# A change to a kernel

A Trainium2 kernel in Tile. Each change is traced through the code before it is run; then its result is given, and at the end why.

## The inputs

From the reference program:

~~~python
D_MODEL = 1024
BATCH = 1
SEQ = 256
DEPTH = 2
GRID_W = 64
ROPE_THETA = 10000.0
Q_BLOCK = 128
EPS = 1e-6
GQA_HEADS = 8
GQA_KV_HEADS = 2
GQA_GROUP = GQA_HEADS // GQA_KV_HEADS
GQA_HEAD_DIM = D_MODEL // 16
GQA_Q_W = GQA_HEADS * GQA_HEAD_DIM
GQA_KV_W = GQA_KV_HEADS * GQA_HEAD_DIM
MLA_HEADS = 8
MLA_NOPE_DIM = D_MODEL // 16
MLA_ROPE_DIM = D_MODEL // 32
MLA_V_DIM = D_MODEL // 16
MLA_QK_DIM = MLA_NOPE_DIM + MLA_ROPE_DIM
MLA_Q_RANK = (3 * D_MODEL) // 8
MLA_KV_RANK = D_MODEL // 4
MLA_OUT_W = MLA_HEADS * MLA_V_DIM
D_FF = 4 * D_MODEL
SPLIT_SIZES = (GQA_Q_W, GQA_KV_W, GQA_KV_W, MLA_Q_RANK, MLA_KV_RANK, MLA_ROPE_DIM, 2 * D_MODEL)
IN_W = sum(SPLIT_SIZES)
SPLIT_POINTS = [int(v) for v in np.cumsum(SPLIT_SIZES)[:-1]]
CHUNK = 64
RET_HEADS = 4
RET_DK = 64
RET_DV = 64
RET_THETA = 10000.0
DIFF_HEADS = 4
DIFF_DK = 64
DIFF_DV = 2 * DIFF_DK
ROPE_THETA_2 = 500000.0
ROPE_DIMS = DIFF_DK // 4
GLA_HEADS = 4
GLA_DK = 32
GLA_DV = 64
GLA_RANK = 16
N_GROUPS = 8
def setup_inputs(seed=0):
    out = dict(first_inputs(seed))
    for name, value in second_inputs(seed + 1).items():
        if name != "x":
            out[name + "_2"] = value
    return out
def setup_inputs(seed=0):
    import zlib
    import numpy as np
    out = dict(_drawn_inputs(seed))
    spreads = {}
    factors = {'b_mod_2': 2.992,
     'norm1_g_2': 8.0,
     'norm2_g_2': 5.113,
     'ret_norm_g_2': 8.0,
     'diff_q_g_2': 8.0,
     'diff_k_g_2': 8.0,
     'lam_q1_2': 8.0,
     'lam_k1_2': 8.0,
     'lam_q2_2': 8.0,
     'lam_k2_2': 8.0,
     'diff_sub_g_2': 8.0,
     'gla_w_a2_2': 3.653,
     'gla_b_a_2': 8.0,
     'gla_norm_g_2': 8.0,
     'router_b_2': 3.259}
    for name, (base, spread) in spreads.items():
        noise = np.random.default_rng([zlib.crc32(name.encode()), seed]).standard_normal(out[name].shape)
        drawn = base * np.exp(spread * noise) if base else spread * noise
        out[name] = jnp.asarray(drawn.astype(out[name].dtype))
    for name, factor in factors.items():
        out[name] = (out[name] * factor).astype(out[name].dtype)
    return out
~~~

## The kernel

This version passes the check below. Parts that the changes do not touch are left out, as marked.

~~~python
import math
from contextlib import ExitStack
import numpy as np
import concourse.bass as bass
import concourse.tile as tile
from concourse import mybir
from concourse._compat import with_exitstack
F = mybir.dt.float32
R = mybir.dt.float32r
BF = mybir.dt.bfloat16
I32 = mybir.dt.int32
U8 = mybir.dt.uint8
AF = mybir.ActivationFunctionType
OP = mybir.AluOpType
AX = mybir.AxisListType
PSUM = bass.MemoryType.PSUM
# ... lines 17 to 41 left out
    row = np.repeat(np.arange(rows, dtype=np.float32), 64)
# ... lines 43 to 53 left out
def constants():
# ... lines 55 to 80 left out
        same = (i[:, None] // blk) == (i[None, :] // blk)
# ... lines 82 to 88 left out
    hm = (i[:, None] // 32) == np.arange(4)[None, :]
    b2.add("hmask", hm)
# ... lines 91 to 97 left out
    m8 = _f32(np.stack(masks, 1)).reshape(128, -1)
    return np.concatenate(b.parts, 1), np.concatenate(b2.parts, 1), m8, b.cols, b2.cols
# ... lines 100 to 116 left out
def build(ctx, tc, I, out, cols, cols2, dbg=None):
# ... lines 118 to 125 left out
    def bank():
        return ps.tile([128, 512], F, name="bank", tag="bank", bufs=8)
    def mm(o, a, b, start, stop=False):
        pe.matmul(o, a, b, start=start, stop=stop, skip_group_check=True)
    def warm(n):
        p = bank()
        for _ in range(n):
# ... lines 133 to 135 left out
    def t2(shape=(128, 512), dt=F, name="t2"):
        return wk.tile(list(shape), dt, name=name, tag="t2", bufs=NT2)
# ... lines 138 to 143 left out
    tiles, when = {}, {}
# ... lines 145 to 147 left out
    both = []
    def pump():
        while st["issued"] < len(stream) and st["live"] + max(st["work"], st["reserve"]) < NSLOT:
# ... lines 151 to 154 left out
            if split == "turns":
                both.append((t, src))
                if len(both) == 2:
                    for ks, c in [(slice(a, a + TK), slice(0, n)) for a in range(0, k, TK)] if k == 8 else [
                            (slice(0, k), slice(0, 512)), *[(slice(a, a + KQ), slice(512, n)) for a in range(0, k, KQ)]]:
# ... lines 160 to 169 left out
    def done(name):
        tiles.pop(name)
# ... lines 172 to 189 left out
    def drain():
        while pieces:
            pieces.pop(0)()
    gt = {}
    def plan():
        late = []
        for name, _, k, n, split in stream:
# ... lines 197 to 201 left out
            elif split and split != "turns":
                for kk, c0, c1 in split:
                    grans.append((name, kk, c0, c1))
    def ahead(limit):
        while gst["next"] < min(limit, len(grans)):
# ... lines 207 to 213 left out
            act.activation(hi[:, :n], src, AF.Copy)
# ... lines 215 to 220 left out
    def low_part():
        if low:
            a, b, c, _ = low.pop(0)
            dve.tensor_tensor(a, b, c, op=OP.subtract)
    def gran(name, kk, c0):
# ... lines 226 to 231 left out
        if pieces:
            pieces.pop(0)()
            if not st["ffn"]:
                return gt.pop(i)
# ... lines 236 to 240 left out
        return gt.pop(i)
# ... lines 242 to 251 left out
    def chan_part(name, kk, c0, c1, bh, bl, k, banks, start, stop):
        wh, wl = gran(name, kk, c0)
        for c in range((c1 - c0) // 128):
            o = banks[c // 2][:, (c % 2) * 256:(c % 2) * 256 + 256]
            s = start and c % 2 == 0
            sl = slice(c * 128, (c + 1) * 128)
# ... lines 258 to 311 left out
    def turn_mod(back):
        for l in range(DEPTH):
# ... lines 314 to 319 left out
            act.activation(row, p[:16, :128], AF.Copy)
# ... lines 321 to 343 left out
    def rstd(ss, n, late=False):
# ... lines 345 to 354 left out
        for _ in range(3):
# ... lines 356 to 359 left out
    def diag(col, eng=None):
        d = wk.tile([128, 128], F, name="dg", tag="dg", bufs=6)
        (eng or dve).tensor_scalar(d, ident, col, None, op0=OP.mult)
        return d
    def to_pair(hi, lo, src, scale=None):
        if scale is None:
            act.activation(hi, src, AF.Copy)
            dve.tensor_tensor(lo, src, hi.bitcast(F), op=OP.subtract)
        else:
            act.activation(hi, src, AF.Copy, scale=scale)
            dve.scalar_tensor_tensor(lo, src, scale, hi.bitcast(F), op0=OP.mult, op1=OP.subtract)
    def norm_t(*a, **kw):
        for _ in norm_steps(*a, **kw):
            pass
    def norm_steps(src, dg, n, hi, lo, A, B=None):
        for k0 in range(0, n, 2):
# ... lines 376 to 395 left out
            for k, h in hs:
                act.activation(hi[:, k], h, AF.Copy)
                (pool if k % 2 else dve).tensor_tensor(lo[:, k], h, hi[:, k].bitcast(F), op=OP.subtract)
            yield
    def x_stats(steps=False):
# ... lines 401 to 408 left out
        if steps:
# ... lines 410 to 415 left out
    def x_hat(dst):
        r = x_stats()
        ahead(gst["use"] + NSPLIT)
        for h in range(2):
            for t in range(2):
                sl = slice(h * 512, (h + 1) * 512)
                if t:
                    dve.tensor_scalar(dst[:, t, sl], x[:, t, sl], r[:, t:t + 1], None, op0=OP.mult)
                else:
                    act.activation(dst[:, t, sl], x[:, t, sl], AF.Copy, scale=r[:, t:t + 1])
# ... lines 426 to 430 left out
        row = wk.tile([128, 256], F, name="trow", tag="brow", bufs=1)
        dve.tensor_copy(row, p[:, :256])
        return row
    def bcast_row(col):
        r = wk.tile([128, D], F, name="brow", tag="brow", bufs=1)
        for h in range(2):
# ... lines 437 to 440 left out
            if h:
                act.activation(r[:, 512:], p, AF.Copy)
# ... lines 443 to 445 left out
    class Post:
# ... lines 447 to 455 left out
        def add(self, sq=None):
# ... lines 457 to 463 left out
            for h in range(2):
                for t in range(2):
                    sl = slice(h * 512, (h + 1) * 512)
                    dve.scalar_tensor_tensor(x[:, t, sl], self.ag[h, t], r[:, t:t + 1], x[:, t, sl], op0=OP.mult, op1=OP.add)
    def next_norm(steps, n=2):
        for _ in range(n):
            next(steps)
        def before(k):
            if 1 <= k <= 4 - n:
                next(steps)
# ... lines 474 to 476 left out
    def mod_tail(keep=0):
        while len(mod_late) > keep:
            l, s, acc = mod_late.pop(0)
# ... lines 480 to 483 left out
    def mod_ops():
        while True:
# ... lines 486 to 490 left out
            l, s = mod_q.pop(0)
# ... lines 492 to 562 left out
    def soft_norm(P, su):
# ... lines 564 to 566 left out
        act.activation(P[:, 1], P[:, 1], AF.Copy, scale=r[:, 1:2])
        return P
    def attention(n, qk, heads_of, pair, vsrc, fill):
        Sb, PD, PT, full_, PS, cnt = {}, {}, {}, [], {}, {}
        for i in range(n + 4):
            if i < n:
                Sb[i] = qk(i)
            for h in full_:
                s = t2((128, 2, 256), name="PTs")
                src = PT.pop(h).rearrange("p (k q) -> p k q", k=2)
                if (h + h // 4) % 2:
                    act.activation(s, src, AF.Copy)
# ... lines 579 to 583 left out
            if 0 <= i - 1 < n:
                PD[i - 1] = soft(Sb.pop(i - 1))
            if 0 <= i - 2 < n:
                PD[i - 2] = soft_norm(*PD[i - 2])
            fill(i)
            for h in sorted(PS):
                if h % 2 == 0 and h + 1 in PS:
# ... lines 591 to 594 left out
                    PS.pop(h), PS.pop(h + 1)
# ... lines 596 to 599 left out
            P = PD.pop(u)
            for j, (h, t) in enumerate(heads_of(u)):
# ... lines 602 to 610 left out
    def first_layer(l):
# ... lines 612 to 618 left out
        if l == 0:
            stats.pop(0)()
        before = next_norm(norm_steps(x_chunk, None, 8, uh, ul, V(l, "pre_mix_g") if l else put_col(st["first"])), 2 if l else 1)
# ... lines 622 to 633 left out
        for i, a, b in IN_TILES:
            if i == 0:
                CT = slot("CT", [128, 2, 5, 256], R)
            o = [bank() for _ in range(2)]
# ... lines 638 to 653 left out
            for t in range(2):
                act.activation(Z[:, t, a:b], o[t][:, :b - a], AF.Copy, scale=rx[0][:, t:t + 1])
# ... lines 656 to 669 left out
        def rope_a():
# ... lines 671 to 675 left out
            for _ in range(ROPE_WAIT):
# ... lines 677 to 706 left out
        ok = [[bank() for _ in range(2)] for _ in range(2)]
# ... lines 708 to 712 left out
        for t in range(2):
            for h in range(2):
                kv = ok[t][h].rearrange("p (h e) -> p h e", e=128)
                act.activation(kb4[:, t, h * 4:h * 4 + 4, 0:64], kv[:, :, 0:64], AF.Copy, scale=r4[:, 2 + t:3 + t])
                act.activation(vb4[:, t, h * 4:h * 4 + 4, :], kv[:, :, 64:128], AF.Copy, scale=r4[:, 2 + t:3 + t])
        oq = [[bank() for _ in range(2)] for _ in range(2)]
# ... lines 719 to 723 left out
        for t in range(2):
            for h in range(2):
                act.activation(qb[:, t, h * 384:(h + 1) * 384], oq[t][h][:, :384], AF.Copy, scale=r4[:, t:t + 1])
# ... lines 727 to 750 left out
        def gate(g):
            o = [bank() for _ in range(2)]
# ... lines 753 to 769 left out
        for _ in gate(0):
            pass
        last = gate(1)
        for _ in range(6):
            next(last)
        for _ in ra_:
# ... lines 776 to 780 left out
        for t in range(2):
# ... lines 782 to 784 left out
            act.activation(qT[:, :, t * 128:(t + 1) * 128], p.rearrange("p (a q) -> p a q", a=4), AF.Copy, scale=0.125)
# ... lines 786 to 790 left out
        for _ in last:
# ... lines 792 to 797 left out
        def lat_t(h):
# ... lines 799 to 804 left out
            if h % 2:
                act.activation(A2[h][:96], src, AF.Copy)
            else:
                dve.tensor_copy(A2[h][:96], src)
        def scores(u):
# ... lines 810 to 813 left out
            else:
                a = A2.pop(u - 8)
# ... lines 816 to 822 left out
        def beside():
# ... lines 824 to 827 left out
            for g in range(2):
                o = [bank() for _ in range(2)]
# ... lines 830 to 848 left out
        def fill(i):
            if FILL_MOD[0] < i < FILL_MOD[1]:
                next(mod_gen)
            for _ in range(BESIDE[i]):
                next(bs_)
# ... lines 854 to 857 left out
        attention(16, scores, heads_of, lambda h: (Y[:, h // 8 * 2, h % 8 // 2], Y[:, h // 8 * 2 + 1, h % 8 // 2]), vsrc, fill)
# ... lines 859 to 861 left out
        for g in range(2):
# ... lines 863 to 866 left out
            def merge(o, c):
# ... lines 868 to 871 left out
                return [lambda: dve.scalar_tensor_tensor(tb, G[:, 8 + c:10 + c], 1.0, o, op0=OP.add, op1=OP.mult),
                        lambda: pool.tensor_tensor(tb, TA[:, c:c + 2], tb, op=OP.add),
                        lambda: act.activation(hi, tb, AF.Copy, scale=0.5), low]
# ... lines 875 to 877 left out
        for _ in range(2):
            pieces.pop(0)()
# ... lines 880 to 903 left out
        before = next_norm(norm_steps(x_chunk, None, 8, uh, ul, V(l, "pre_ffn_g")))
        H = slot("H", [128, 2, 2, 4, 256], R)
        def up(j):
            nm = "up%d_%d" % (l, j)
            o = [bank() for _ in range(2)]
# ... lines 909 to 913 left out
            def evac(b):
                hh = t2(name="hh")
                hi, lo = (H[:, j % 2, q, b * 2:b * 2 + 2] for q in range(2))
                return [lambda: act.activation(hh, o[b], AF.Relu), lambda: act.activation(hh, hh, AF.Square),
                        lambda: act.activation(hi, hh, AF.Copy),
# ... lines 919 to 931 left out
        acc = [[bank() for _ in range(2)] for _ in range(2)]
# ... lines 933 to 963 left out
    BD_DVE = (0, 1, 3, 5)
# ... lines 965 to 968 left out
    def tables():
# ... lines 970 to 1007 left out
        for ct, sn, a, w in ((cosR, sinR, 0, 32), (cosD, sinD, 32, 8)):
            for h in range(2):
                dve.tensor_copy(ct[:, :, h * w:(h + 1) * w], k3[:, :, a:a + w])
                dve.tensor_scalar(sn[:, :, h * w:(h + 1) * w], u3[:, :, a:a + w], 1.0 if h else -1.0, None, op0=OP.mult)
                yield
        for l in range(DEPTH):
            li = 0.8 - 0.6 * math.exp(-0.3 * l)
            pr, sm, ex = t2((128, 2, 64), name="pr"), small(2), small(2)
            for i, (a, b) in enumerate((("lam_q1_2", "lam_k1_2"), ("lam_q2_2", "lam_k2_2"))):
                dve.tensor_tensor(pr[:, i], RW(l, a), RW(l, b), op=OP.mult)
            dve.tensor_reduce(sm, pr, axis=AX.X, op=OP.add)
            act.activation(ex, sm, AF.Exp)
            dve.tensor_tensor(neglam[l], ex[:, 1:2], ex[:, 0:1], op=OP.subtract)
            dve.tensor_scalar(neglam[l], neglam[l], -li, None, op0=OP.add)
            yield
            dve.tensor_scalar(gsub[l], RW(l, "diff_sub_g_2"), 1.0 - li, None, op0=OP.mult)
            for nm in ("ret_norm_g_2", "gla_norm_g_2"):
                dve.tensor_scalar(RW(l, nm), RW(l, nm), 0.5, None, op0=OP.mult)
    def stream_second(l):
        w = kp(I["w_in_2"][l])
        add("H%d" % l, w[:, :, 3072:3344], 8, 272, full(8, 272))
        add("G%d" % l, w[:, :, 2560:3072], 8, 512, full(8, 512))
        for nm, a in (("D1", 1024), ("D2", 1536), ("D3", 2048), ("R1", 0), ("R2", 512)):
            add("%s_%d" % (nm, l), w[:, :, a:a + 512], 8, 512, full(8, 512))
        for h in range(2):
            add("out%d_%d" % (l, h), kp(I["w_out_2"][l])[:, :, h * 512:(h + 1) * 512], 8, 512, "out")
        for i in range(NE // 2):
            for nm, src, k, n in (("g", I["w_gate_2"], 8, 512), ("u", I["w_up_2"], 8, 512), ("d", I["w_down_2"], 4, 1024)):
                for e in (2 * i, 2 * i + 1):
                    rows = "o (k p) n -> p (o k) n" if nm == "d" and i == NE // 2 - 1 else "o (p k) n -> p (o k) n"
                    def of(e=e, nm=nm, src=src, rows=rows):
                        if e < FIXED:
                            return src[l, e:e + 1].rearrange(rows, p=128)
                        if nm == "g":
                            who[l, e] = nc.sync.value_load(listed[l][0][0:1, e - FIXED:e - FIXED + 1], min_val=0, max_val=NE - 1)
                        return src[l, bass.ds(who[l, e], 1)].rearrange(rows, p=128)
                    add("e%s%d_%d" % (nm, l, e), of, k, n, "turns" if nm in TURNS and i == NE // 2 - 1 else None)
    listed, who = {}, {}
    def head_norm(src, g, e, gate, dest, over=None):
        y, hold = t2((128, g, e), name="y"), {}
        def squares():
            sq, ss = t2((128, g * e), name="sq"), small(g)
            act.activation(sq, src, AF.Square)
            dve.tensor_reduce(ss, sq.rearrange("p (g e) -> p g e", e=e), axis=AX.X, op=OP.add)
            if over is None:
                hold["r"] = rstd(ss, e)
                return
            ee, r = small(g), small(g)
            pool.tensor_tensor(ee, over, over, op=OP.mult)
            pool.tensor_scalar(ee, ee, EPS, None, op0=OP.mult)
            pool.tensor_scalar(r, ss, 1.0 / e, None, op0=OP.mult)
            pool.tensor_tensor(r, r, ee, op=OP.add)
            pool.tensor_tensor(r, r, mhalf[:, :g], op=OP.pow)
            hold["r"] = r
        def norm():
            dve.tensor_tensor(y, src.rearrange("p (g e) -> p g e", e=e), hold["r"][:, :, None].to_broadcast([128, g, e]), op=OP.mult)
        def gated():
            if len(gate.shape) == 2:
                dve.tensor_tensor(dest, y.rearrange("p (t g) e -> p t (g e)", t=2), gate.rearrange("p (t c) -> p t c", t=2), op=OP.mult)
            else:
                dve.tensor_tensor(dest.rearrange("p t (g e) -> p t g e", e=e), y.rearrange("p (t g) e -> p t g e", t=2), gate, op=OP.mult)
        return [squares, norm, gated]
    def silu_gate(src, gain, dest):
        th = t2((128, 512), name="th")
        def second():
            dve.scalar_tensor_tensor(th, th, 1.0, src, op0=OP.add, op1=OP.mult)
            pool.tensor_tensor(dest.rearrange("p (g e) -> p g e", e=64), th.rearrange("p (g e) -> p g e", e=64),
                               gain[:, None, :].to_broadcast([128, 8, 64]), op=OP.mult)
        return [lambda: act.activation(th, src, AF.Tanh, scale=0.5), second]
    def second_mix(l):
        reserve(6)
        ms = lambda i: modc[l][:, i * 8:i * 8 + 8]
        c2 = slot("c2", [128, C2W + 224 + 1536 + 128])
        act.dma_start(c2[:, :C2W], I["cst2"])
        m8 = c2[:, C2W:C2W + 224].bitcast(U8)[:, :7 * 128].rearrange("p (v s) -> p v s", v=7)
        def K2(name):
            a, b = cols2[name]
            return c2[:, a:b]
        decay = K2("decay").rearrange("p (h t) -> p h t", h=4)
        GB = slot("GB", [128, 4096])
# ... lines 1088 to 1094 stand in the diff
        QK = DA[:, 0:2048].rearrange("p (s t e) -> p s t e", s=2, t=2)
        dv = DA[:, 2048:3072].rearrange("p (t e) -> p t e", t=2)
        dqT = DA[:, 3072:4096].rearrange("p (h q) -> p h q", h=4)
        a1 = small(8)
        dve.scalar_tensor_tensor(a1, ms(1), 1.0, V(l, "norm1_g_2"), op0=OP.add, op1=OP.mult)
        HT = slot("HT", [128, 2, 8, 256], R)
        hh, hl = HT[:, 0], HT[:, 1]
        before = next_norm(norm_steps(x_hat(DA[:, :2048].rearrange("p (t e) -> p t e", t=2)), None, 8, hh, hl, a1, ms(0)))
        oa, ob = bank(), bank()
        for k in range(8):
            before(k)
            wh, wl = gran("H%d" % l, k, 0)
            mm(oa[:, :256], wh[:, 0:128], hh[:, k], k == 0)
            mm(oa[:, :256], wh[:, 0:128], hl[:, k], False)
            mm(oa[:, :256], wl[:, 0:128], hh[:, k], False, k == 7)
            for t in range(2):
                q = slice(t * 128, (t + 1) * 128)
                mm3(ob[:, t * 256:(t + 1) * 256], hh[:, k, q], hl[:, k, q], wh[:, 16:272], wl[:, 16:272], k == 0 and t == 0, k == 7)
        done("H%d" % l)
        ahead(gst["use"] + 2)
        gaT = t2((16, 256), name="gaT")
        dve.tensor_copy(gaT, oa[:16, :256])
        act.activation(gr, ob, AF.Copy)
        rg_ = c2[:, C2W + 1760:].rearrange("p (s c t e) -> p s c t e", s=2, c=2, t=2)
        gcol = [small(1), small(1)]
        for s_, nm in enumerate(("diff_q_g_2", "diff_k_g_2")):
            g16 = RW(l, nm)
            pool.tensor_tensor(rg_[:, s_, 0], cosD, g16[:, None, 0:16].to_broadcast([128, 2, 16]), op=OP.mult)
            for a, b in ((0, 8), (8, 0)):
                pool.tensor_tensor(rg_[:, s_, 1, :, a:a + 8], sinD[:, :, a:a + 8], g16[:, None, b:b + 8].to_broadcast([128, 2, 8]), op=OP.mult)
            pool.tensor_scalar(gcol[s_], V(l, nm), 1.0, K2("norot"), op0=OP.subtract, op1=OP.mult)
            pool.tensor_scalar(gcol[s_], gcol[s_], 1.0, 1.0 if s_ else 0.125, op0=OP.add, op1=OP.mult)
        pool.tensor_copy(m8, GB[:, 2560:2560 + 896].rearrange("p (v s) -> p v s", v=7))
        oa, ob = bank(), bank()
        for k in range(8):
            wh, wl = gran("G%d" % l, k, 0)
            for c in range(2):
                o = oa[:, c * 256:(c + 1) * 256]
                sl = slice(c * 128, (c + 1) * 128)
                mm(o, wh[:, sl], hh[:, k], k == 0 and c == 0)
                mm(o, wh[:, sl], hl[:, k], False)
                mm(o, wl[:, sl], hh[:, k], False, k == 7)
            for t in range(2):
                q = slice(t * 128, (t + 1) * 128)
                mm3(ob[:, t * 256:(t + 1) * 256], hh[:, k, q], hl[:, k, q], wh[:, 256:512], wl[:, 256:512], k == 0 and t == 0, k == 7)
        done("G%d" % l)
        ahead(gst["use"] + 2)
        act.activation(gq, oa[:, 0:256], AF.Copy, scale=32 ** -0.5)
        dve.tensor_copy(gk, oa[:, 256:512])
        act.activation(GB[:, 512:1024], ob, AF.Copy)
        if l == 0:
            turn_mod(False)
        p = bank()
        for t in range(2):
            mm(p[:, t * 128:(t + 1) * 128], gaT[:, t * 128:(t + 1) * 128], wa2[:, l], t == 0, True)
        zt, ab = t2((128, 2, 128), name="zt"), t2((128, 256), name="ab")
        la = t2((128, 2, 128), name="la")
        dve.tensor_tensor(zt, p[:, :256].rearrange("p (t c) -> p t c", t=2), RW(l, "gla_b_a_2")[:, None, :].to_broadcast([128, 2, 128]), op=OP.add)
        ztf = zt.rearrange("p t c -> p (t c)")
        act.activation(ab, ztf, AF.Abs)
        act.activation(ab, ab, AF.Exp, scale=-1.0)
        act.activation(ab, ab, AF.Ln, bias=1.0)
        dve.tensor_scalar(ztf, ztf, 0.0, 1.0 / 16.0, op0=OP.min, op1=OP.mult)
        later(lambda: dve.scalar_tensor_tensor(la.rearrange("p t c -> p (t c)"), ab, -1.0 / 16.0, ztf, op0=OP.mult, op1=OP.add))
        MX = slot("MX", [128, 4096])
# ... lines 1160 to 1169 stand in the diff
        pool.memset(rqbd, 0.0)
        sgate = wk.tile([128, 2, 512], F, name="sgate", tag="brow", bufs=1)
        def proj(nm, evac):
            o = [bank() for _ in range(2)]
            for k in range(8):
                tok_part(nm, k, 0, 512, hh, hl, k, o, k == 0, k == 7)
                yield
            done(nm)
            later(*evac(o))
        def qk_evac(s):
            def f(o):
                ss, hold_ = small(16), {}
                v4 = QK[:, s].rearrange("p t (g e) -> p t g e", e=64)
                def squares(t):
                    sq = t2(name="sq")
                    act.activation(sq, o[t], AF.Square)
                    dve.tensor_reduce(ss[:, t * 8:(t + 1) * 8], sq.rearrange("p (g e) -> p g e", e=64), axis=AX.X, op=OP.add)
                def norm(t):
                    dve.tensor_tensor(v4[:, t], o[t].rearrange("p (g e) -> p g e", e=64),
                                      hold_["r"][:, t * 8:(t + 1) * 8][:, :, None].to_broadcast([128, 8, 64]), op=OP.mult)
                def turn():
                    rb = t2((128, 2, 8, 16), name="rb")
                    for a, b in ((0, 8), (8, 0)):
                        pool.tensor_tensor(rb[:, :, :, a:a + 8], v4[:, :, :, b:b + 8], rg_[:, s, 1][:, :, None, a:a + 8].to_broadcast([128, 2, 8, 8]), op=OP.mult)
                    pool.tensor_tensor(v4[:, :, :, 0:16], v4[:, :, :, 0:16], rg_[:, s, 0][:, :, None, :].to_broadcast([128, 2, 8, 16]), op=OP.mult)
                    pool.tensor_tensor(v4[:, :, :, 0:16], v4[:, :, :, 0:16], rb, op=OP.add)
                return [lambda: squares(0), lambda: squares(1), lambda: hold_.update(r=rstd(ss, 64, True)),
                        lambda: norm(0), lambda: norm(1), turn]
            return f
        for _ in proj("D1_%d" % l, qk_evac(0)):
            pass
        if l == 0:
            turn_mod(True)
        GA = slot("GA", [128, 4096])
        wt = GA[:, 0:2048].rearrange("p (t v q) -> p t v q", t=2, v=8)
        kw = GA[:, 2048:4096].rearrange("p (t v q) -> p t v q", t=2, v=8)
        sa = cols2["seg"][0]
        for t in range(2):
            p, q = bank(), bank()
            mm(p, la[:, t], c2[:, sa:sa + 512], True, True)
            if t == 0:
                mm(q, la[:, t], c2[:, sa + 512:sa + 1024], True, True)
            else:
                mm(q[:, :384], la[:, t], c2[:, sa + 512:sa + 896], True, True)
                mm(q[:, 384:], la[:, t], K2("prefix"), True, True)
            act.activation(wt[:, t, 0:4], p.rearrange("p (v q) -> p v q", v=4), AF.Exp)
            act.activation(wt[:, t, 4:8], q.rearrange("p (v q) -> p v q", v=4), AF.Exp)
        def keys(t):
# ... lines 1218 to 1224 stand in the diff
            rb = [t2((128, 8, 64), name="rb2") for _ in range(2)]
            def turn(t):
                v = o[t].rearrange("p (g e) -> p g e", e=64)
                for a, b in ((0, 32), (32, 0)):
                    dve.tensor_tensor(rb[t][:, :, a:a + 32], v[:, :, b:b + 32], sinR[:, t, a:a + 32][:, None, :].to_broadcast([128, 8, 32]), op=OP.mult)
            def rest(t):
                v = o[t].rearrange("p (g e) -> p g e", e=64)
                dve.tensor_tensor(rt[t], v, cosR[:, t][:, None, :].to_broadcast([128, 8, 64]), op=OP.mult)
                pool.tensor_tensor(rt[t], rt[t], rb[t], op=OP.add)
                hold["rt"] = rt
            return [lambda: turn(0), lambda: rest(0), lambda: turn(1), lambda: rest(1)]
        hold = {}
        def r2(o):
            rg = t2((128, 512), name="rg")
            def out_of(t):
                act.activation(rg[:, t * 256:(t + 1) * 256], o[t][:, 256:512], AF.Copy)
                dve.tensor_copy(rv[:, t], o[t][:, 0:256])
            return [lambda: out_of(0), lambda: out_of(1)] + silu_gate(rg, RW(l, "ret_norm_g_2"), sgate[:, 0])
        def d3(o):
            return [lambda: act.activation(dv[:, 0], o[0], AF.Copy), lambda: dve.tensor_copy(dv[:, 1], o[1])]
        later(*silu_gate(gr, RW(l, "gla_norm_g_2"), sgate[:, 1]))
        MT = []
        out_o = [None, None]
        def out_part(h, ks):
            nm = "out%d_%d" % (l, h)
            if out_o[h] is None:
                out_o[h] = [bank() for _ in range(2)]
            for k in ks:
                tok_part(nm, k, 0, 512, MT[0][:, 0], MT[0][:, 1], k, out_o[h], k == OUT_ORDER[0][0], k == OUT_ORDER[-1][-1])
        def to_mt(k0):
            p = bank()
            for k in (k0, k0 + 1):
                for t in range(2):
                    pe.transpose(p[:, (k - k0) * 256 + t * 128:(k - k0) * 256 + t * 128 + 128], mixed[:, t, k * 128:(k + 1) * 128], ident)
            to_pair(MT[0][:, 0, k0:k0 + 2], MT[0][:, 1, k0:k0 + 2], p.rearrange("p (k q) -> p k q", k=2))
        def rest():
            yield from proj("D2_%d" % l, qk_evac(1))
            yield from proj("D3_%d" % l, d3)
            yield from proj("R1_%d" % l, r1)
            yield from proj("R2_%d" % l, r2)
        rr_ = rest()
        def fill(n=1):
# ... lines 1267 to 1297 stand in the diff
        for t in range(2):
            for h in range(4):
                oo = o[:, t * 256 + h * 64:t * 256 + h * 64 + 64]
                e = slice(h * 64, (h + 1) * 64)
                mm(oo, Am[:, t, h], gv[:, t, e], True, t == 0)
                if t:
                    mm(oo, Am[:, 2, h], gv[:, 0, e], False, True)
        drain()
        first = head_norm(o, 8, 64, sgate[:, 1], mixed[:, :, 768:1024])
        first.pop(0)()
        free(2)
        MT.append(slot("MT", [128, 2, 8, 256], R))
        reserve(0)
        for t in range(2):
            p, q = bank(), bank()
            for h in range(4):
                hs = slice(h * 128, (h + 1) * 128)
                pe.transpose(p[:, hs], QK[:, 0, t, hs], ident)
                pe.transpose(q[:, hs], QK[:, 1, t, hs], ident)
            tk = slice(t * 128, (t + 1) * 128)
            act.activation(dqT[:, :, tk], p.rearrange("p (h q) -> p h q", h=4), AF.Copy, scale=gcol[0])
            q4 = q.rearrange("p (h q) -> p h q", h=4)
            dve.tensor_scalar(kbd[0:64, :, 0, tk], q4[0:64], gcol[1][0:64], None, op0=OP.mult)
            act.activation(kbd[64:128, :, 1, tk], q4[64:128], AF.Copy, scale=gcol[1][64:128])
            fill(1)
        later(*first)
        rkT = DA[:, 1536:2048].rearrange("p (a q) -> p a q", a=2)
        Ws = [(DA[:, a * 768:a * 768 + 512].rearrange("p (j q) -> p j q", j=2),
               DA[:, a * 768 + 512:a * 768 + 768].rearrange("p (j q) -> p j q", j=2)) for a in range(2)]
        def ret_t(t):
            rt = hold["rt"]
            p = bank()
            for a in range(4):
                pe.transpose(p[:, a * 128:(a + 1) * 128], rt[t][:, 2 * a:2 * a + 2, :].rearrange("p g e -> p (g e)"), ident)
            tk = slice(t * 128, (t + 1) * 128)
            p4 = p.rearrange("p (a q) -> p a q", a=4)
            dve.tensor_copy(rqbd[0:64, :, 0, tk], p4[0:64, 0:2])
            act.activation(rqbd[64:128, :, 1, tk], p4[64:128, 0:2], AF.Copy)
            act.activation(rkT[:, :, tk], p4[:, 2:4], AF.Copy)
        def ret_scores(a):
            p, q = bank(), bank()
            mm(p, rkT[:, a, 0:128], rqbd[:, a].rearrange("p j q -> p (j q)"), True, True)
            mm(q[:, :256], rkT[:, a, 128:256], rqbd[:, a, :, 128:256], True, True)
            w0, w1 = Ws[a]
            dve.tensor_tensor(w0, p.rearrange("p (j q) -> p j q", j=2), decay[:, 2 * a:2 * a + 2, :], op=OP.mult)
            dve.tensor_tensor(w1, q[:, :256].rearrange("p (j q) -> p j q", j=2), decay[:, 2 * a:2 * a + 2, 0:128], op=OP.mult)
        dm = K2("dmask")
        units = [(h, t) for h in range(4) for t in range(2)]
        Sb, PD, AT = {}, {}, {}
        oD = []
        def d_scores(h, t):
            n = 128 * (t + 1)
            b = bank()
            v = b[:, :2 * n].rearrange("p (j k) -> p j k", j=2)
            mm(b[:, :2 * n], dqT[:, h, t * 128:(t + 1) * 128], kbd[:, h, :, 0:n], True, True)
            dve.tensor_scalar(v[:, :, n - 64:n], v[:, :, n - 64:n], dm, None, op0=OP.add)
            return v
        def d_soft(v, n, first_sum):
            nm, su = small(2), small(1)
            dve.tensor_reduce(nm, v, axis=AX.X, op=OP.max, negate=True)
            P = t2((128, 2, 256), name="P")
            for j, s_ in enumerate((first_sum, su)):
                act.activation(P[:, j, :n], v[:, j], AF.Exp, bias=nm[:, j:j + 1], accum_out=s_)
            return P, first_sum, su, n
        def d_join(P, su0, su1, n):
            r = small(1)
            dve.reciprocal(r, su1)
            dve.scalar_tensor_tensor(r, r, neglam[l], su0, op0=OP.mult, op1=OP.mult)
            dve.scalar_tensor_tensor(P[:, 0, :n], P[:, 1, :n], r, P[:, 0, :n], op0=OP.mult, op1=OP.add)
            return P
        def d_norm(pr):
            return head_norm(oD.pop(0), 4, 128, gsub[l][:, None, None, :].to_broadcast([128, 2, 2, 128]),
                             mixed[:, :, 256 + pr * 256:512 + pr * 256], sums[pr])
        nu = len(units)
        sums = [small(4) for _ in range(2)]
        turned = None
        for i in range(nu + 4):
            if i < nu:
                Sb[i] = d_scores(*units[i])
            a, h = None, turned
            if turned is not None:
                a = t2((128, 3, 128), name="aT")
                src = AT.pop(h)[:, :384].rearrange("p (b q) -> p b q", b=3)
                (act.activation(a, src, AF.Copy) if h % 2 else dve.tensor_copy(a, src))
# ... lines 1382 to 1384 left out
            if 0 <= i - 1 < nu:
                h1, t1 = units[i - 1]
                j1 = t1 * 2 + h1 % 2
                PD[i - 1] = d_soft(Sb.pop(i - 1), 128 * (t1 + 1), sums[h1 // 2][:, j1:j1 + 1])
# ... lines 1389 to 1394 left out
            fill(DIFF_FILL[i])
            if a is not None:
                if h % 2 == 0:
                    oD.append(bank())
                for tt in range(2):
                    od = oD[0][:, tt * 256 + h % 2 * 128:tt * 256 + h % 2 * 128 + 128]
                    hs = slice(h * 128, (h + 1) * 128)
# ... lines 1402 to 1409 left out
            P = PD.pop(i - 3)
# ... lines 1411 to 1417 left out
        for _ in rr_:
# ... lines 1419 to 1426 left out
        for a in range(2):
            w0, w1 = Ws[a]
            for j in range(2):
                h = 2 * a + j
                e = slice(h * 64, (h + 1) * 64)
# ... lines 1432 to 1455 left out
        for h in range(2):
            out_part(h, OUT_ORDER[3])
            done("out%d_%d" % (l, h))
            sl = slice(h * 512, (h + 1) * 512)
# ... lines 1460 to 1466 left out
    def list_turns(cnt, pl3, wg3, nblk_i, eid_i, plI, wgI):
# ... lines 1468 to 1478 left out
        for a in (0, 16):
            J = slice(a, a + 16)
# ... lines 1481 to 1501 left out
    def second_moe(l):
        ms = lambda i: modc[l][:, i * 8:i * 8 + 8]
        a2, b2, ra = route_ahead[l]
        xT = [t2((128, 2, 256), name="xT") for _ in range(4)]
        steps = x_stats(True)
        def turn(k0, on_act):
# ... lines 1508 to 1513 left out
            if on_act:
                act.activation(xT[k0 // 2], v, AF.Copy)
# ... lines 1516 to 1521 left out
        steps[0]()
        steps[1]()
# ... lines 1524 to 1533 left out
        steps[2]()
        steps[3]()
        rx = steps[4]()
# ... lines 1537 to 1550 left out
        for h in range(2):
            for t in range(2):
                act.activation(xr[t][h], x[:, t].rearrange("p (c k) -> p k c", k=8)[:, h * 4:h * 4 + 4], AF.Copy, scale=rx[:, t:t + 1])
# ... lines 1554 to 1556 left out
        b4 = bi.rearrange("p (g u w) -> p g u w", u=2, w=2)
        mx, s2 = small(32, name="mx").rearrange("p (g u) -> p g u", u=2), small(32, name="s2").rearrange("p (g u) -> p g u", u=2)
        dve.tensor_tensor(mx, b4[:, :, :, 0], b4[:, :, :, 1], op=OP.max)
        dve.tensor_tensor(s2, b4[:, :, :, 0], b4[:, :, :, 1], op=OP.add)
# ... lines 1561 to 1604 left out
        act.activation(cnt, p[:, 0:32], AF.Copy)
# ... lines 1606 to 1614 left out
        def hot(i):
            A = slice(2 * i, 2 * i + 2) if i < FIXED // 2 else slice(2 * i - FIXED, 2 * i - FIXED + 2)
# ... lines 1617 to 1623 left out
        def place(oh, og, between=None):
# ... lines 1625 to 1647 left out
            act.activation(oT, p[:, :256].rearrange("p (t q) -> p t q", t=2), AF.Copy)
            dve.tensor_copy(gp, p[:, 256:257])
            return hg, (oT, gp)
        def evac_y(py, gp, last=False):
            y = [(quarter("wl", R), quarter("wl", R)) for _ in range(2)]
# ... lines 1653 to 1661 left out
        def combine(i, oT, y):
            if not acc:
                acc.extend([bank(), bank()] for _ in range(2))
            for h in range(2):
                sl = slice(h * 512, (h + 1) * 512)
# ... lines 1667 to 1680 left out
        def block(at):
                e = pool.value_load(eid_i[0:1, bass.ds(at, 1)], min_val=0, max_val=NE - 1)
                cur = wk.tile([128, 2, 2], F, name="cur", tag="cur", bufs=1)
                for j, v in enumerate((plI, wgI)):
# ... lines 1685 to 1707 left out
                act.activation(oT, p[:, :256].rearrange("p (t q) -> p t q", t=2), AF.Copy)
# ... lines 1709 to 1717 left out
                act.activation(gs_, pg, AF.Copy)
                dve.tensor_copy(us_, pu)
                p = bank()
                for j, a in enumerate((gs_, us_)):
# ... lines 1722 to 1731 left out
                act.activation(y[0:64], py[0][0:64], AF.Copy)
# ... lines 1733 to 1738 left out
        for i in range(NE // 2):
            ea, eb = 2 * i, 2 * i + 1
            last = i == NE // 2 - 1
            def two(nm, n, lhs, outs):
                ta, tb_ = tiles["e%s%d_%d" % (nm, l, ea)], tiles["e%s%d_%d" % (nm, l, eb)]
                order = [(k, hf) for k in range(n) for hf in range(len(outs))]
                for k, hf in sorted(order, key=lambda v: v[1]) if last else order:
                    c, o = slice(hf * 512, (hf + 1) * 512), outs[hf]
# ... lines 1747 to 1756 left out
            if i == 0:
                for _ in range(3):
# ... lines 1759 to 1764 left out
            if last:
                for t in range(2):
                    for h in range(2):
                        sl = slice(h * 512, (h + 1) * 512)
# ... lines 1769 to 1771 left out
            if i == 1:
                for _ in range(5):
                    next(turns)
            if i == 2:
                for _ in turns:
# ... lines 1777 to 1780 left out
            for a in (0, 256) if last else (0,):
                sl = slice(a, a + 256 if last else 512)
                dve.tensor_tensor(u_[:, sl], sg[:, sl], pu[:, sl], op=OP.mult)
            def turn_u(n=1):
                for a in range(0, 4, 4 // n):
# ... lines 1786 to 1792 left out
                    else:
                        act.activation(uT[:, a:b], v, AF.Copy)
# ... lines 1795 to 1818 left out
    for _ in side.pop():
# ... lines 1820 to 1840 left out
def kernel(**inputs):
# ... lines 1842 to 1844 left out
    c1, c2, m8, cols, cols2 = constants()
    given = {name: np.ascontiguousarray(inputs[name]) for name in _INS}
    given.update(cst=c1, cst2=c2, m8=m8)
# ... lines 1848 to 1857 left out
~~~

## The check

Each version is built for the chip and then run in the instruction-level simulator with its race detector on. The run must end, and the outputs must be finite and agree with the reference within bounds. A version can fail by a data race, a semaphore race, a deadlock, NaN or inf, wrong values, a read of memory that it has not written, or a refusal by the build. The simulator fills memory that was never written with NaN and refuses most reads of bytes that still belong to an earlier tile. Tile gives a tile its slot at its first write; tiles of one tag take their slots in the order in which the code first writes them, while other ready work may be reordered; a deadlock over slots is found when the kernel is built. The race detector takes semaphore waits and drains, with what follows from them, as order. Queue order serves between TensorE's matmuls and transposes, except in the row-tile case below; on another engine it does not order a compute instruction's write after an earlier compute instruction's read, whatever the distance. It also counts as data races, when nothing orders them, two engines on one PSUM bank and 32-partition quadrant, reads included; two matmuls from different row tiles of one tiling mode into one bank and quadrant; and two Pool instructions in which different Q7 cores both read or both write the same 16 partitions, the cores being counted from each operand's start partition. A wait on an engine's compute instruction covers its earlier compute instructions. Most reads of SBUF or PSUM bytes last written under another tensor's name are refused, padding included.

## Change 1, to the kernel above

~~~diff
--- before.py
+++ after.py
@@ -1088,7 +1088,7 @@
         gq, gk = GB[:, 0:256], GB[:, 256:512]
         gv = GB[:, 512:1024].rearrange("p (t e) -> p t e", t=2)
         gr = GB[:, 1024:1536]
-        qbd = GB[:, 1536:2560].rearrange("p (t h q) -> p t h q", t=2, h=4)
+        qw0 = GB[:, 1536:2560].rearrange("p (v q) -> p v q", v=8)
         Am = GB[:, 2560:4096].rearrange("p (t h q) -> p t h q", t=3, h=4)
         act.dma_start(GB[:, 2560:2560 + 896], I["m8"])
         DA = slot("DA", [128, 4096])
@@ -1160,10 +1160,6 @@
         mixed = MX[:, :2048].rearrange("p (t e) -> p t e", t=2)
         kbd = MX[:, 2048:4096].rearrange("p (h j k) -> p h j k", h=4, j=2)
         pool.memset(kbd, 0.0)
-        hm = K2("hmask")
-        for t in range(2):
-            tk = slice(t * 128, (t + 1) * 128)
-            pool.tensor_tensor(qbd[:, t], gq[:, tk][:, None, :].to_broadcast([128, 4, 128]), hm[:, :, None].to_broadcast([128, 4, 128]), op=OP.mult)
         cw = C2W + 224
         rv = c2[:, cw:cw + 512].rearrange("p (t e) -> p t e", t=2)
         rqbd = c2[:, cw + 512:cw + 1536].rearrange("p (a j q) -> p a j q", a=2, j=2)
@@ -1218,7 +1214,14 @@
             nv = 8 - t
             tk = slice(t * 128, (t + 1) * 128)
             dve.tensor_tensor(kw[:, t, :nv], wt[:, t, :nv], gk[:, tk][:, None, :].to_broadcast([128, nv, 128]), op=OP.mult)
+        def queries(eng, t, dest, a, b):
+            eng.tensor_tensor(dest, wt[:, t, a:b], gq[:, t * 128:(t + 1) * 128][:, None, :].to_broadcast([128, b - a, 128]), op=OP.mult)
+        qw1 = [t2((128, 4, 128), name="qw") for _ in range(2)]
+        queries(pool, 0, qw0[:, 0:3], 0, 3)
         keys(0)
+        queries(dve, 0, qw0[:, 3:7], 3, 7)
+        queries(pool, 1, qw1[0], 0, 4)
+        queries(pool, 1, qw1[1], 4, 8)
         pieces.insert(0, lambda: keys(1))
         def r1(o):
             rt = [wk.tile([128, 512], F, name="rt", tag="macc", bufs=NACC).rearrange("p (g e) -> p g e", e=64) for _ in range(2)]
@@ -1267,31 +1270,27 @@
             for _ in range(n):
                 next(rr_, None)
         fill(3)
-        steps = [(t, v) for t in range(2) for v in range(7)] + [(1, 7)]
-        bds = {}
-        def spread(i):
-            if i < len(steps):
-                t, v = steps[i]
-                bds[i] = t2((128, 4, 128), name="bd")
-                (dve if i in BD_DVE else pool).tensor_tensor(bds[i], qbd[:, t], wt[:, t, v][:, None, :].to_broadcast([128, 4, 128]), op=OP.mult)
-        spread(0)
-        spread(1)
-        for i, (t, v) in enumerate(steps):
+        for t, vs in ((0, (-1, 0, 1, 2)), (0, (3, 4, 5, 6)), (1, (-1, 0, 1, 2)), (1, (3, 4, 5, 6)), (1, (7,))):
             tk = slice(t * 128, (t + 1) * 128)
-            if v == 0:
-                p = bank()
-                mm(p, gk[:, tk], qbd[:, t].rearrange("p h q -> p (h q)"), True, True)
-                act.activation(Am[:, t], p.rearrange("p (h q) -> p h q", h=4), AF.Copy)
-            p = bank()
-            mm(p, kw[:, t if v < 7 else 0, v], bds.pop(i).rearrange("p h q -> p (h q)"), True, True)
-            spread(i + 2)
-            p4 = p.rearrange("p (h q) -> p h q", h=4)
-            if v < 7:
-                dve.copy_predicated(Am[:, t], m8[:, v][:, None, :].to_broadcast([128, 4, 128]), p4)
-            else:
-                act.activation(Am[:, 2], p4, AF.Copy)
-            fill(1)
-            if v == 6:
+            b4 = [bank() for _ in range(4)]
+            for j, v in enumerate(vs):
+                for h in range(4):
+                    r, o = slice(h * 32, h * 32 + 32), b4[h][:, j * 128:(j + 1) * 128]
+                    if v < 0:
+                        mm(o, gk[r, tk], gq[r, tk], True, True)
+                    else:
+                        mm(o, kw[r, t if v < 7 else 0, v], qw1[v // 4][r, v % 4] if t else qw0[r, v], True, True)
+            for j, v in enumerate(vs):
+                for h in range(4):
+                    o = b4[h][:, j * 128:(j + 1) * 128]
+                    if v < 0:
+                        act.activation(Am[:, t, h], o, AF.Copy)
+                    elif v < 7:
+                        dve.copy_predicated(Am[:, t, h], m8[:, v], o)
+                    else:
+                        act.activation(Am[:, 2, h], o, AF.Copy)
+            fill(3)
+            if vs[-1] == 6:
                 pool.memset(Am[64:128, t, :, 0:64], 0.0)
         fill(1)
         o = bank()
~~~

### Trace

1. The diff, hunk by hunk.
- Hunk 1: `qbd` is replaced by `qw0`, the same bytes `GB[:, 1536:2560]` viewed as [128, 8, 128].
- Hunk 2: the `hmask` read and the two Pool writes of `qbd` go.
- Hunk 3: `queries` writes `wt * gq` into `qw0[:, 0:3]` (Pool), `qw0[:, 3:7]` (DVE) and two new tag-`t2` tiles `qw1` (Pool).
- Hunk 4: `bds` and `spread` go. Five groups take four `bank()` tiles each. Matmuls contract over 32 partitions per head, evacuated per head into `Am`. `fill(3)` runs per group.

2. What was removed. The `qbd` writes waited on `gq` and `c2`. The new readers of `gq` are traced reads of `GB` and get their own waits on `act.activation(gq, oa[:, 0:256], ...)`. No later printed line names `qbd`, `hm` or `bds`.

3. Is the product unchanged? `hm = (i // 32) == arange(4)`, so `qbd[p, t, h, q] = gq[p, q]` for p in head h's 32 partitions and zero elsewhere. The old matmul gave the sum over those 32 partitions of `kw[p, k] * gq[p, q] * wt[p, t, v, q]`. The new one slices `r = slice(h*32, h*32+32)` on both operands, with `qw = wt * gq`. The terms are the same; dropped terms were exact zeros, and multiplying by a mask of 1.0 changed nothing. The `v < 0` case, `gk[r, tk]` against `gq[r, tk]`, is the old `v == 0` extra matmul.

4. Are the indices written before they are read?
- t=0 reads `qw0[r, v]` for v 0..6. Writes cover 0:3 and 3:7. Index 7 is unwritten and unread.
- t=1 reads `qw1[v // 4][r, v % 4]`: v=0 gives tile 0 row 0, v=3 tile 0 row 3, v=4 tile 1 row 0, v=7 tile 1 row 3. The writes are `wt[:, 1, 0:4]` and `wt[:, 1, 4:8]`, both filled by the `AF.Exp` activations.
- v=7 reads `kw[r, 0, 7]`; `keys(0)` has nv=8, so it is written.
- `kw[:, 1, 0:7]` comes from `keys(1)`, put at the head of `pieces`. It is popped in `gran`. Before the first t=1 group come `fill(3)` three times: 9 steps, which are eight k-steps of D2 and the first of D3. The old code had 3+7 steps. The printed `if pieces: pieces.pop(0)()` pops the head at the first `gran` call, far ahead of step 9.

5. Legal operands. `gq`, `gk`, `wt`, `kw` are fp32 SBUF, so Pool touches no PSUM. Matmul operands both start at partition 0, 32, 64 or 96, with K=32, 128 stationary columns and N=128. The Trainium skill, "TensorE: Matmul & The Clock Gate", lists tile positions at 0/32/64/96 taken from the operands' start partitions, and a four-way row packing at K=32. The output starts at partition 0 and spans 128 partitions. `copy_predicated(Am[:, t, h], m8[:, v], o)` has three [128, 128] operands, one from PSUM, with SBUF operands starting at partition 0.

6. Row tiles and banks. Within a group, head h writes only `b4[h]`, so one row tile per bank, and four live tiles hold four banks. Group 1 puts j=0..3 at columns 0, 128, 256, 384 of each bank, 512 in total. Each matmul has `start=True`. The Trainium skill, "PSUM — Partial Sum Buffer", says this clears bits over the bank and leaves data; nothing accumulates here, so column block 0 survives the start of block 1. When a slot passes to another row tile or to a full-array matmul, the new tile's first write waits for the release of the old tile, which follows its ACT and DVE readers, which waited on the matmuls. The last group writes only columns 0:128 and reads only those.

7. Two engines on one bank. In groups 1 and 3, ACT reads `b4[h][:, 0:128]` and DVE reads columns 128:512 of the same tile. Tile serialises two engines on one bank within a tile. The order is also forced by data: `copy_predicated` into `Am[:, t, h]` follows the ACT write of the same `Am[:, t, h]`. ACT on head h+1 beside DVE on head h uses another bank. Per head the overwrite order stays -1, 0, ..., 6, then the Pool memset after `vs[-1] == 6`, as before.

8. Can the eight bank slots deadlock? Outside `b4`, the live banks are the `proj` pairs.
- Group 1 comes after 3 steps: D2 holds 2 banks, D1's pair may await its evac pieces; 2+2+4 = 8.
- `fill(3)` continues D2 in banks already held. Group 2 needs four more; group 1's four release after their evacuation, which needs only group 1's matmuls and `m8`.
- The next `fill(3)` runs steps 7, 8, 9: D2 ends, its evac is queued, D3 opens 2 banks. Group 3 then sees D2 (2) + D3 (2) + 4 = 8, provided D1's evac has been emitted. Eight or more `gran` calls have passed since it was queued, against `keys(1)`, six evac pieces and two gate pieces; `tok_part` and `later` are left out, so the exact pop count cannot be formed.
- Steps 10..15 stay in D3. Group 5 sees at most D2, D3 and 4.
- Steps 16..18: D3 ends at 16, R1 opens at 17. The total before the final `fill(1)` is 3+15 = 18, equal to the old 3+15, so later code sees the same generator state.
The peak reaches 8 and no printed line exceeds it. A group's matmuls interleave over h, but each waits only on releases whose readers come earlier in program order.

9. Tag `t2`. The two `qw1` tiles live from `queries` until groups 4 and 5. The old code held two or three `bd` tiles through the same loop, so the count during the loop does not rise. They are first written before the `th` tile of the later `silu_gate`, in code order. `NT2` is left out, so the margin is not computed. No new tag and no larger shape: [128, 4, 128] fp32 is 2 KiB, as `bd` was.

10. Neighbours. Pool runs `queries` three times with operands all starting at partition 0, so each core keeps its own 16 partitions. `qw0[:, 0:3]` and `qw0[:, 3:7]` are disjoint bytes, `GB` columns 1536:1920 and 1920:2432, with no earlier reader. DVE's two SBUF inputs start in quadrant 0. The new Pool instructions wait on the Exp of `wt`, which precedes them on ACT and depends on no later Pool work.

11. Weighing. No certain fault was found. Values match term for term, and every read index has a writer. The possible faults, in order of meeting: a slot deadlock at build, since the bank count touches 8 with the pop count unseen; a builder limit on the row tile at partition 96; a row-tile bank conflict. The riskiest new access is the 32-row matmul into PSUM, closed by `o = b4[h][:, j * 128:(j + 1) * 128]`, which gives each row tile its own bank. The forecast is that the version passes.

Verdict before the run: it passes the check (chance of passing: 72 in 100).

### Result

The version passed the check. It also gave the right result on a Trainium2 chip.

## Why change 1 passed

A near version failed with a data race:

~~~text
PsumBankConflict: PSUM bank conflict (core 0): PE WRITE(bank_9022) and the earlier PE WRITE(bank_9022) both use PSUM bank 6, partitions 0-31, and nothing orders them: the earlier instruction is PE instruction #4860 and engine PE is only synchronized with PE instructions through #4838. PSUM collision: two Tensor Engine matmuls from different row tiles (stationary operands at SBUF partitions 0 and 32, tiling mode 32x128) write the same PSUM bank quadrant (partitions 0-127 and 0-127) without ordering. The PE array runs different row tiles of one tiling mode concurrently; on trn2 this is NRT error 1004 (PSUM_COLLISION) at 4 or more fp32 columns per matmul and silently wrong sums at 1-2 columns.
[cut]
~~~

From that version to this one (the hunks that bear on the fault; 2 others are left out):

~~~diff
--- before.py
+++ after.py
@@ -1271,24 +1271,25 @@
                 next(rr_, None)
         fill(3)
-        steps = [(t, v) for t in range(2) for v in range(7)] + [(1, 7)]
-        def by_head(keys_, q):
-            p = bank()
-            for h in range(4):
-                r = slice(h * 32, h * 32 + 32)
-                mm(p[:, h * 128:(h + 1) * 128], keys_[r], q[r], True, True)
-            return p
-        for i, (t, v) in enumerate(steps):
+        for t, vs in ((0, (-1, 0, 1, 2)), (0, (3, 4, 5, 6)), (1, (-1, 0, 1, 2)), (1, (3, 4, 5, 6)), (1, (7,))):
             tk = slice(t * 128, (t + 1) * 128)
-            if v == 0:
-                p = by_head(gk[:, tk], gq[:, tk])
-                act.activation(Am[:, t], p.rearrange("p (h q) -> p h q", h=4), AF.Copy)
-            p = by_head(kw[:, t if v < 7 else 0, v], qw[t][v // 4][:, v % 4])
-            p4 = p.rearrange("p (h q) -> p h q", h=4)
-            if v < 7:
-                dve.copy_predicated(Am[:, t], m8[:, v][:, None, :].to_broadcast([128, 4, 128]), p4)
-            else:
-                act.activation(Am[:, 2], p4, AF.Copy)
-            fill(1)
-            if v == 6:
+            b4 = [bank() for _ in range(4)]
+            for j, v in enumerate(vs):
+                for h in range(4):
+                    r, o = slice(h * 32, h * 32 + 32), b4[h][:, j * 128:(j + 1) * 128]
+                    if v < 0:
+                        mm(o, gk[r, tk], gq[r, tk], True, True)
+                    else:
+                        mm(o, kw[r, t if v < 7 else 0, v], qw1[v // 4][r, v % 4] if t else qw0[r, v], True, True)
+            for j, v in enumerate(vs):
+                for h in range(4):
+                    o = b4[h][:, j * 128:(j + 1) * 128]
+                    if v < 0:
+                        act.activation(Am[:, t, h], o, AF.Copy)
+                    elif v < 7:
+                        dve.copy_predicated(Am[:, t, h], m8[:, v], o)
+                    else:
+                        act.activation(Am[:, 2, h], o, AF.Copy)
+            fill(3)
+            if vs[-1] == 6:
                 pool.memset(Am[64:128, t, :, 0:64], 0.0)
         fill(1)
~~~

The change contracts each head over its own 32 partitions, `r = slice(h * 32, h * 32 + 32)`, so the four heads are four row tiles of the array. The rule that decides the case is in the Trainium skill, "PSUM — Partial Sum Buffer", and in the message: two matmuls from different row tiles of one tiling mode may not write one bank and quadrant without an order, and queue order does not give one.

The line that keeps it right is `b4 = [bank() for _ in range(4)]` with `o = b4[h][:, j * 128:(j + 1) * 128]`. The bank is chosen by head and the column block by `j`, so a bank sees one row tile while its tile lives. A reused slot is written only after the earlier tile's readers finish.

The near version's `by_head` took one `p = bank()` and wrote `p[:, h * 128:(h + 1) * 128]` for all four heads. The message names two PE writes to `bank_9022`, bank 6, with stationary operands at partitions 0 and 32 in tiling mode 32x128: these are the start partitions of h=0 and h=1 in `by_head`. Disjoint columns did not help. With 128 columns per matmul, the message's rule gives error 1004 on trn2 (not run). The older kernel wrote each such bank with one full-array matmul.

The trace in hindsight. Step 6 decided it: `b4[h]` gives each row tile its own bank.

Step 8's "D3 ends at 16, R1 opens at 17" holds for the matmuls. `proj` yields eight times, so D3's last matmuls are issued at step 16, while `done(nm)` and the queuing of D3's evacuation run at step 17, just before R1 takes its banks. Of its six evac pieces, the first five suffice to free D1's banks: `norm(1)` is their last reader, and `turn` does not read them.

Steps 4 and 8 rested on left-out parts of `gran`, `tok_part` and `later`; step 9 on `NT2`. The build settles the bank and `t2` deadlock doubts, and the build and chip run settle the row tile at partition 96.

To carry over. When a change splits one 128-partition contraction into 32-partition matmuls, list the stationary operand's start partition and the output bank of each matmul, and check that no two start partitions share a bank and quadrant without a wait or an explicit drain. Separate columns of one bank do not count as separation.
